# A change to a kernel

A Trainium2 kernel in Tile. Each change is traced through the code before it is run; then its result is given, and at the end why.

## The inputs

From the reference program:

~~~python
D_MODEL = 4096
BATCH = 1
SEQ = 256
DEPTH = 1
MIX_W = D_MODEL
HEAD_DIM = 128
ATTN_W = MIX_W // 2
CONV_W = MIX_W - ATTN_W
N_ATTN_HEADS = ATTN_W // HEAD_DIM
N_CONV_GROUPS = CONV_W // HEAD_DIM
BLOCK = 256
TOPK = 3
QCHUNK = 32
CONV_WIDTH = 3
NUM_BUCKETS = 32
MAX_DISTANCE = 128
EPS = 1e-6
PROJ_W = 4 * ATTN_W + 4 * CONV_W
kernel_name = "hymba_moba_shortconv_t5bias"
_drawn_inputs = setup_inputs
def setup_inputs(seed: int = 0) -> dict:
    key = jax.random.key(seed)
    ks = jax.random.split(key, 8)
    x = jax.random.normal(ks[0], (BATCH, SEQ, D_MODEL), jnp.float32)
    norm_gain = 1.0 + 0.02 * jax.random.normal(ks[1], (DEPTH, D_MODEL), jnp.float32)
    w_in = jax.random.normal(ks[2], (DEPTH, D_MODEL, PROJ_W), jnp.float32) * D_MODEL ** -0.5
    conv_w = jax.random.normal(ks[3], (DEPTH, CONV_WIDTH, CONV_W), jnp.float32) * CONV_WIDTH ** -0.5
    w_out = jax.random.normal(ks[4], (DEPTH, ATTN_W + CONV_W, D_MODEL), jnp.float32) * (ATTN_W + CONV_W) ** -0.5
    rel_bias = 0.5 * jax.random.normal(ks[5], (NUM_BUCKETS, N_ATTN_HEADS), jnp.float32)
    final_gain = 1.0 + 0.02 * jax.random.normal(ks[6], (D_MODEL,), jnp.float32)
    return {"x": x, "norm_gain": norm_gain, "w_in": w_in, "conv_w": conv_w,
            "w_out": w_out, "rel_bias": rel_bias, "final_gain": final_gain}
def setup_inputs(seed=0):
    import zlib
    import numpy as np
    out = dict(_drawn_inputs(seed))
    spreads = {}
    factors = {'norm_gain': 3.477, 'final_gain': 7.926, 'rel_bias': 5.913}
    for name, (base, spread) in spreads.items():
        noise = np.random.default_rng([zlib.crc32(name.encode()), seed]).standard_normal(out[name].shape)
        drawn = base * np.exp(spread * noise) if base else spread * noise
        out[name] = jnp.asarray(drawn.astype(out[name].dtype))
    for name, factor in factors.items():
        out[name] = (out[name] * factor).astype(out[name].dtype)
    return out
~~~

## The kernel

This version passes the check below.

~~~python
from contextlib import ExitStack
import numpy as np
import concourse.bass as bass
import concourse.tile as tile
from concourse import mybir
from concourse._compat import with_exitstack
from concourse.masks import make_identity
F32 = mybir.dt.float32
F32R = mybir.dt.float32r
BF16 = mybir.dt.bfloat16
AF = mybir.ActivationFunctionType
ALU = mybir.AluOpType
AX = mybir.AxisListType
P = 128
S = 256
D = 4096
KT = D // P
NQ = KT // 2
H = 16
HG = 4
NDP = 4
EPS = 1e-6
SCALE = 128 ** -0.5
MASKED = -1e30
B = 512
QUAD = 4 * B
WARM = 12
AHEAD = 2
RING = 3
SLOT = 4
LO = 4
HI = 2
AHEAD_HI = 8
LEAD = 2
KEPT = 13
BUCKETS = 32
COPIES = 32
EDGES = [16, 19, 21, 24, 27, 31, 35, 40, 46, 52, 59, 67, 77, 87, 99, 113]
SEVEN = frozenset((0, 2, 3, 5, 7, 8, 10, 12))
FIRST = (1, 3, 5, 7, 0, 9, 2, 11, 4, 8, 6, 10, 13, 12, 14, 15)
USUAL = (0, 1, 2, 3, 4, 5, 6, 7, 8, 9, 10, 11, 12, 13, 14, 15)
N_PAIRS = 16
PAIRS = [x for g in range(4) for x in (((0, 1), g), ((2, 3), g))]
PAIRS += [x for g in range(4) for x in (((4, 6), g), ((7, 5), g))]
ORDERS = [FIRST] + [USUAL] * (N_PAIRS - 1) + [FIRST] + [USUAL] * (NDP - 1)
SEVENS = [SEVEN] * (N_PAIRS + NDP)
SEVENS[0] = SEVENS[N_PAIRS] = SEVEN - {0, 2, 3, 5, 7}
SEVENS[1] = SEVEN - {0, 2, 3, 5}
SEVENS[N_PAIRS + 1] = SEVEN - {0, 2}
RAISE = {(1, 3): 7, (1, 5): 0, (1, 7): 2, (1, 9): 3, (1, 11): 5,
         (N_PAIRS, 6): 3, (N_PAIRS, 8): 5, (N_PAIRS, 11): 7, (N_PAIRS + 1, 5): 0, (N_PAIRS + 1, 7): 2}
M_AT = {(15, 3): 1, (15, 5): 3, (15, 7): 5, (15, 8): 7, (15, 9): 0, (15, 10): 9, (15, 11): 2,
        (15, 13): 11, (15, 14): 4, (15, 15): 8, (16, 0): 6, (16, 2): 10, (16, 3): 13, (16, 5): 12,
        (16, 7): 14, (16, 9): 15}
@with_exitstack
def hymba_layer(ctx: ExitStack, tc: tile.TileContext, xT, xres, gain, w, convw, wout,
                relb, onehot, fgain, out):
    nc = tc.nc
    PSUM = bass.MemoryType.PSUM
    ps_ = ctx.enter_context(tc.tile_pool(name="ps", bufs=1, space=PSUM))
    dram = ctx.enter_context(tc.tile_pool(name="dram", bufs=1, space=bass.MemoryType.DRAM))
    const = ctx.enter_context(tc.tile_pool(name="const", bufs=1, side="left"))
    g_sb = const.tile([P, KT], F32, name="g_sb")
    ident = const.tile([P, P], F32, name="ident")
    make_identity(nc, ident)
    rT = const.tile([P, 2], F32, name="rT")
    rQ = const.tile([P, 2], F32, name="rQ")
    cw = const.tile([P, 16, 3], F32, name="cw")
    sx = const.tile([P, 2, NDP], F32, name="sx")
    ss = const.tile([P, 2, 2 * NDP], F32, name="ss")
    const.tile([P, 8], F32, name="pad")
    bias_d = dram.tile([H, COPIES, 384], F32, name="bias_d")
    m_d = dram.tile([NQ, P, 4 * P], F32, name="m_d")
    kt = ctx.enter_context(tc.tile_pool(name="kt", bufs=1, side="left"))
    wp = ctx.enter_context(tc.tile_pool(name="wp", bufs=1, side="left"))
    ep = ctx.enter_context(tc.tile_pool(name="ep", bufs=1, side="left"))
    right = ExitStack()
    pool = right.enter_context(tc.tile_pool(name="attn", bufs=1, side="right"))
    cur = {"pool": pool}
    def bank(n):
        return ps_.tile([P, 512], F32, name=f"p{n}")
    zero = pool.tile([P, 512], BF16, name="zero", tag="qk", bufs=2)
    nc.vector.memset(zero, 0.0)
    warm = bank(1)
    for _ in range(WARM):
        nc.tensor.matmul(warm, zero[:, :P], zero, start=True, stop=True)
    spare = const.tile([P, 2], F32, name="spare")
    nc.scalar.copy(spare, zero[:, :2])
    A = {}
    def operands(q):
        A[q] = kt.tile([P, 7 if q in SEVEN else 4, 2, P], F32R, name=f"k{q}")
        return A[q]
    def sums_of(c):
        for dst, a, b, op in ((4, 0, 2, ALU.subtract), (5, 4, 1, ALU.subtract),
                              (6, 3, 5, ALU.add), (0, 1, 0, ALU.subtract)):
            nc.vector.tensor_tensor(c[:, dst], c[:, a], c[:, b], op)
    def parts(dst, c):
        nc.scalar.copy(dst[:, :, 0], c)
        nc.vector.tensor_tensor(dst[:, :, 1], c, dst[:, :, 0].bitcast(F32), ALU.subtract)
    def x_load(q):
        xr = pool.tile([P, 2, S], F32, name="xr", tag="pt", bufs=4)
        nc.sync.dma_start(xr, xT[q].rearrange("p (k t) -> p k t", k=2))
        return xr
    def x_scaled(q, xr):
        c = ep.tile([P, 8, P], F32, name="c", bufs=2)
        for j in range(2):
            nc.scalar.activation(c[:, 2 * j:2 * j + 2], xr[:, j].rearrange("p (a b) -> p a b", a=2),
                                 AF.Copy, scale=g_sb[:, 2 * q + j:2 * q + j + 1])
        return c
    def x_parts(q, xr):
        dst = operands(q)
        if q in SEVENS[0]:
            c = x_scaled(q, xr)
            sums_of(c)
            parts(dst, c[:, :7])
            return
        for j in range(2):
            d, xk = dst[:, 2 * j:2 * j + 2], xr[:, j].rearrange("p (a b) -> p a b", a=2)
            g = g_sb[:, 2 * q + j:2 * q + j + 1]
            nc.scalar.activation(d[:, :, 0], xk, AF.Copy, scale=g)
            nc.vector.scalar_tensor_tensor(d[:, :, 1], xk, g, d[:, :, 0].bitcast(F32),
                                           op0=ALU.mult, op1=ALU.subtract)
    def m_load(q):
        c = ep.tile([P, 8, P], F32, name="c", bufs=2)
        nc.sync.dma_start(c[:, :4], m_d[q].rearrange("p (a b) -> p a b", a=4))
        return c
    def m_parts(q, c):
        dst = operands(q)
        if q in SEVENS[N_PAIRS]:
            sums_of(c)
            parts(dst, c[:, :7])
        else:
            parts(dst[:, :4], c[:, :4])
    def made_up(q, c):
        sums_of(c)
        parts(A[q][:, 4:7], c[:, 4:7])
        parts(A[q][:, :1], c[:, :1])
    def squares(n):
        p, t = divmod(n, 2)
        xq = pool.tile([P, 2, B], F32, name="xq", tag="qk"[t]).rearrange("p n c -> p (n c)")
        nc.sync.dma_start(xq, xres[p][:, t * 2 * B:(t + 1) * 2 * B])
        nc.scalar.activation(xq, xq, AF.Square, accum_out=sx[:, t, p:p + 1])
    def rsqrt(dst, ps, n):
        v = const.tile([P, n], F32, name="rs_v", tag=f"rs_v{n}")
        s = const.tile([P, n], F32, name="rs_s", tag=f"rs_s{n}")
        nc.vector.tensor_scalar(v, ps, 1.0 / D, EPS, op0=ALU.mult, op1=ALU.add)
        nc.scalar.activation(s, v, AF.Sqrt)
        nc.vector.reciprocal(dst, s)
        nc.vector.tensor_tensor(s, dst, dst, ALU.mult)
        nc.vector.tensor_tensor(s, s, v, ALU.mult)
        nc.vector.tensor_scalar(s, s, -0.5, 1.5, op0=ALU.mult, op1=ALU.add)
        nc.vector.tensor_tensor(dst, dst, s, ALU.mult)
    def token_scale():
        s2 = const.tile([P, 2], F32, name="s2x")
        nc.vector.tensor_reduce(s2, sx, axis=AX.X, op=ALU.add)
        rsqrt(rT, s2, 2)
        nc.vector.tensor_scalar(rQ, rT, SCALE, None, op0=ALU.mult)
    def r_(t):
        return rT[:, t:t + 1]
    def bias_rows():
        tab = pool.tile([BUCKETS + 1, H], F32, name="tab", tag="lg", bufs=2)
        nc.vector.memset(tab, MASKED)
        nc.sync.dma_start(tab[:BUCKETS], relb)
        oh = pool.tile([BUCKETS + 1, 384], F32, name="oh", tag="bt", bufs=2)
        nc.sync.dma_start(oh, onehot)
        ps = bank(5)
        nc.tensor.matmul(ps[:H, :384], tab, oh, start=True, stop=True)
        row = pool.tile([H, 384], F32, name="row", tag="lg", bufs=2)
        nc.vector.tensor_copy(row, ps[:H, :384])
        return row
    def bias_store(row):
        nc.sync.dma_start(bias_d, row[:, None, :].to_broadcast([H, COPIES, 384]))
    V, Z, Q, K, QK, SM, PT, AM, BT, MT = [{} for _ in range(10)]
    def bias_load(h):
        if h >= H:
            return
        bt = BT[h] = pool.tile([P, 384], F32, name="bt", bufs=2)
        base = bias_d.offset + h * COPIES * 384
        for a in range(0, P, COPIES):
            for c0, c1, at in ((0, S, P - 1), (S, 384, S - 1)):
                nc.sync.dma_start(bt[a:a + COPIES, c0:c1],
                                  bass.AP(tensor=bias_d.tensor, offset=base + at - a,
                                          ap=[[383, COPIES], [1, c1 - c0]]))
    def turn(h, n):
        g, c = h // HG, (h % HG) * P
        ps = bank(n)
        for i, src in enumerate((Q, K)):
            for t in range(2):
                nc.tensor.transpose(ps[:, i * S + t * P:i * S + (t + 1) * P], src[g][:, t, c:c + P], ident)
        QK[h] = pool.tile([P, 512], F32, name="qk", bufs=2)
        nc.scalar.copy(QK[h], ps)
    def scores(h, n):
        qk, bt = QK.pop(h), BT.pop(h)
        ps = bank(n)
        nc.tensor.matmul(ps[:, :S], qk[:, P:S], qk[:, S:], start=True, stop=True)
        nc.tensor.matmul(ps[:, S:384], qk[:, :P], qk[:, S:384], start=True, stop=True)
        lg = pool.tile([P, 384], F32, name="lg", bufs=2)
        nc.vector.tensor_tensor(lg, ps[:, :384], bt, ALU.add)
        bias_load(h + 2)
        st = pool.tile([P, 6], F32, name="st", bufs=5)
        for i, (a, b) in enumerate(((0, S), (S, 384))):
            nc.vector.tensor_reduce(st[:, i:i + 1], lg[:, a:b], axis=AX.X, op=ALU.max, negate=True)
            nc.scalar.activation(lg[:, a:b], lg[:, a:b], AF.Exp, bias=st[:, i:i + 1],
                                 accum_out=st[:, 2 + i:3 + i])
        nc.vector.reciprocal(st[:, 4:6], st[:, 2:4])
        SM[h] = lg, st
    def probs(h, n):
        ps = bank(n)
        lg, st = SM[h]
        for j in range(3):
            nc.tensor.transpose(ps[:, j * P:(j + 1) * P], lg[:, j * P:(j + 1) * P], ident)
        PT[h] = pool.tile([P, 2 * S], F32, name="pt", bufs=4)[:, :384]
        nc.scalar.copy(PT[h], ps[:, :384])
    def values(h, n):
        g, c = h // HG, (h % HG) * P
        v, pt = V[g][:, :, c:c + P], PT.pop(h)
        st = SM.pop(h)[1]
        ps = bank(n)
        nc.tensor.matmul(ps[:, :P], pt[:, S:], v[:, 0], start=True, stop=True)
        nc.tensor.matmul(ps[:, P:S], pt[:, :P], v[:, 0], start=True, stop=False)
        nc.tensor.matmul(ps[:, P:S], pt[:, P:S], v[:, 1], start=False, stop=True)
        AM[h] = pool.tile([P, 2, P], F32, name="am", bufs=2)
        for t in range(2):
            nc.vector.scalar_tensor_tensor(AM[h][:, t], ps[:, t * P:(t + 1) * P], st[:, 5 - t:6 - t],
                                           Z[g][:, t, c:c + P], op0=ALU.mult, op1=ALU.mult)
    def m_tile(k):
        if k % 2 == 0:
            if k < H:
                t = ep.tile([P, 8, P], F32, name="c", bufs=2)[:, :4].rearrange("p (k a) c -> p k (a c)", k=2)
            else:
                t = cur["pool"].tile([P, 2, S], F32, name="mt", bufs=2)
            MT[k // 2] = t
        return MT[k // 2][:, k % 2]
    def m_store(k):
        if k % 2:
            nc.sync.dma_start(m_d[k // 2], MT.pop(k // 2).rearrange("p k t -> p (k t)"))
    def mixed(h, n):
        am = AM.pop(h)
        ps = bank(n)
        for t in range(2):
            nc.tensor.transpose(ps[:, t * P:(t + 1) * P], am[:, t], ident)
        nc.scalar.copy(m_tile(h), ps[:, :S])
        m_store(h)
    cv = {}
    right2 = ExitStack()
    def open_conv():
        right.close()
        cur["pool"] = right2.enter_context(tc.tile_pool(name="conv", bufs=1, side="right"))
        nc.sync.dma_start(cw, convw)
    def conv(k, n):
        j = (k % 4) * P
        s, b = cv["s"][:, :, j:j + P], cv["b"][:, :, j:j + P]
        ps = bank(n)
        for t in range(2):
            nc.tensor.transpose(ps[:, t * P:(t + 1) * P], s[:, t], ident)
        for t in range(2):
            nc.tensor.transpose(ps[:, S + t * P:S + (t + 1) * P], b[:, t], ident)
        y = cur["pool"].tile([P, S], F32, name="y", bufs=2)
        nc.scalar.activation(y, ps[:, :S], AF.Copy, scale=cw[:, k, 2:3])
        for i in (1, 2):
            nc.vector.scalar_tensor_tensor(y[:, i:], ps[:, :S - i], cw[:, k, 2 - i:3 - i], y[:, i:],
                                           op0=ALU.mult, op1=ALU.add)
        nc.vector.tensor_tensor(m_tile(16 + k), ps[:, S:], y, ALU.mult)
        m_store(16 + k)
    ENDS = ((3, 1, 1, "v"), (2, 1, 0, "e"), (4, 0, 0, "u"), (8, 0, 1, "w"))
    def early(acc):
        e, v, u, w_ = (ep.tile([P, B], F32, name=f"e{i}") for i in range(4))
        nc.scalar.copy(e, acc[1])
        nc.vector.tensor_tensor(v, acc[6], e, ALU.add)
        nc.vector.tensor_tensor(u, acc[7], v, ALU.add)
        nc.vector.tensor_tensor(v, acc[5], v, ALU.subtract)
        nc.vector.tensor_tensor(w_, acc[5], u, ALU.subtract)
        return {"e": e, "v": v, "u": u, "w": w_}
    def scaled(es, rows):
        for _, t, n, name in ENDS:
            nc.scalar.activation(es[name], es[name], AF.Copy, scale=rows[n][:, t:t + 1])
    def scaled(e, r):
        nc.scalar.activation(e, e, AF.Copy, scale=r)
    def two_done(dsts, rows):
        acc, es = cur["acc"], cur["es"]
        for b_, t, n, name in ENDS:
            nc.vector.scalar_tensor_tensor(dsts[n][:, t], acc[b_], rows[n][:, t:t + 1], es[name],
                                           op0=ALU.mult, op1=ALU.add)
    def qk_end(g):
        Q[g], K[g] = (pool.tile([P, 2, B], F32, name=x) for x in "qk")
        two_done((Q[g], K[g]), (rQ, rT))
    def vz_end(g):
        V[g], Z[g] = (pool.tile([P, 2, B], F32, name=x, tag=y) for x, y in ("vq", "zk"))
        two_done((V[g], Z[g]), (rT, rT))
        nc.scalar.activation(Z[g], Z[g], AF.Silu)
    def hc_end(g):
        if g == 0:
            open_conv()
        h, s = cur["pool"].tile([P, 2, B], F32, name="ch", tag="hz"), cur["pool"].tile([P, 2, B], F32, name="s")
        cv["s"] = s
        two_done((h, s), (rT, rT))
        nc.vector.tensor_tensor(s, s, h, ALU.mult)
    def zb_end(g):
        z, b = cur["pool"].tile([P, 2, B], F32, name="cz", tag="hz"), cur["pool"].tile([P, 2, B], F32, name="b")
        cv["b"] = b
        two_done((z, b), (rT, rT))
        nc.scalar.activation(z, z, AF.Silu)
        nc.vector.tensor_tensor(b, b, z, ALU.mult)
    fin = {}
    def open_out():
        right2.close()
        fin["pool"] = ctx.enter_context(tc.tile_pool(name="fin", bufs=1, side="right"))
        fin["hg"] = fin["pool"].tile([P, 2, D], F32, name="hg")
        out_load(0)
    def out_load(p):
        nc.sync.dma_start(fin["hg"][:, :, 2 * p * B:2 * (p + 1) * B], xres[p].rearrange("p (t f) -> p t f", t=2))
    def gain_load(p):
        gf = fin["gf"] = ep.tile([P, 8, P], F32, name="c", bufs=2).rearrange("p n c -> p (n c)")
        nc.sync.dma_start(gf, bass.AP(tensor=fgain.tensor, offset=fgain.offset + p * 2 * B,
                                      ap=[[0, P], [1, 2 * B]]))
    def row_of(p, t, n):
        c = 2 * p + n
        return fin["hg"][:, t, c * B:(c + 1) * B]
    def out_early(p, acc):
        v, u = (ep.tile([P, B], F32, name=f"e{i}") for i in range(2))
        x11, x12, x21, x22 = row_of(p, 1, 0), row_of(p, 1, 1), row_of(p, 0, 0), row_of(p, 0, 1)
        nc.scalar.copy(v, acc[1])
        nc.vector.tensor_tensor(x11, x11, v, ALU.add)
        nc.vector.tensor_tensor(v, acc[6], v, ALU.add)
        nc.vector.tensor_tensor(u, acc[7], v, ALU.add)
        nc.vector.tensor_tensor(v, acc[5], v, ALU.subtract)
        nc.vector.tensor_tensor(x12, x12, v, ALU.add)
        nc.vector.tensor_tensor(x21, x21, u, ALU.add)
        nc.vector.tensor_tensor(u, acc[5], u, ALU.subtract)
        nc.vector.tensor_tensor(x22, x22, u, ALU.add)
        gain_load(p)
    def out_end(p, ts=(1, 0), accs=(2, 3, 4, 8)):
        for b_, t, n, _ in ENDS:
            if t not in ts or b_ not in accs:
                continue
            hh = row_of(p, t, n)
            nc.vector.tensor_tensor(hh, cur["acc"][b_], hh, ALU.add)
            sq = ep.tile([P, B], F32, name=f"e{2 + n}")
            nc.scalar.activation(sq, hh, AF.Square, accum_out=ss[:, t, 2 * p + n:2 * p + n + 1])
            nc.vector.tensor_tensor(hh, hh, fin["gf"][:, n * B:(n + 1) * B], ALU.mult)
    def finish(t):
        s2 = const.tile([P, 1], F32, name="s2", bufs=2)
        nc.vector.tensor_reduce(s2, ss[:, t], axis=AX.X, op=ALU.add)
        rf = const.tile([P, 1], F32, name="rf", bufs=2)
        rsqrt(rf, s2, 1)
        for n, (a, b) in enumerate(((0, 512), (512, 1024), (1024, 2048), (2048, 3072), (3072, 4096))):
            row = fin["hg"][:, t, a:b]
            if n == 2:
                nc.scalar.activation(row, row, AF.Copy, scale=rf)
            else:
                nc.vector.tensor_scalar(row, row, rf, None, op0=ALU.mult)
            nc.sync.dma_start(out[t * P:(t + 1) * P, a:b], row)
    quads = [(p, i, q) for p, order in enumerate(ORDERS) for i, q in enumerate(order)]
    raws, xrs, halves, sums, kept_at = {}, {}, {}, {}, []
    def load(n):
        if n >= len(quads):
            return
        p, i, q = quads[n]
        raw = raws[n] = wp.tile([P, QUAD], F32, name="raw", bufs=AHEAD + 1)
        src = w[n] if n < w.shape[0] else wout[n - w.shape[0]]
        if p == 0:
            if i == 0:
                nc.scalar.dma_start(g_sb, gain)
                xr = xrs[q] = pool.tile([P, 2, S], F32, name="xr", tag="pt", bufs=4)
                for j, engine in enumerate((nc.sync, nc.scalar)):
                    engine.dma_start(xr[:, j], xT[q][:, j * S:(j + 1) * S])
            else:
                xrs[q] = x_load(q)
        if n < LEAD:
            for j in range(4):
                nc.sync.dma_start(raw[:, j * B:(j + 1) * B], src[:, j * B:(j + 1) * B])
        else:
            nc.sync.dma_start(raw, src)
    def units_of(n):
        p, i, q = quads[n]
        if q in SEVENS[p]:
            return [(n, "raw", 1, (((1, 1),), ((6, 3),), ((3, 2),))),
                    (n, "sum", 0, (((4, 5),), ((0, 7),))),
                    (n, "sum", 2, (((5, 6),), ((2, 4),)))]
        a, b = (((1, 3), (0, 8)), ((1, 2), (0, 4))), (((3, 3), (2, 8)), ((3, 2), (2, 4)))
        if n < LEAD or p == N_PAIRS + NDP - 1 and i >= KEPT:
            return [(n, "raw", 0, a), (n, "raw", 2, b)]
        return [(n, "raw", 0, a + b)]
    units = [u for n in range(len(quads)) for u in units_of(n)]
    def split(u):
        n, kind, at, products = units[u]
        first = u == 0 or units[u - 1][0] != n
        p, i, q = quads[n]
        if first:
            load(n + AHEAD)
            if p == 0:
                x_parts(q, xrs.pop(q))
            if q in SEVENS[p]:
                raw = raws[n].rearrange("p (b c) -> p b c", b=4)
                t = sums[n] = wp.tile([P, 4, B], F32, name="sum")
                nc.vector.tensor_tensor(t[:, :2], raw[:, 1:3], raw[:, :1].to_broadcast([P, 2, B]), ALU.add)
                nc.vector.tensor_tensor(t[:, 2], t[:, 0], raw[:, 2], ALU.add)
                nc.vector.tensor_tensor(t[:, 3], t[:, 2], raw[:, 3], ALU.add)
        src = raws[n] if kind == "raw" else sums[n].rearrange("p b c -> p (b c)")
        m = len(products) * B
        src = src[:, at * B:at * B + m]
        if p == N_PAIRS + NDP - 1 and i >= KEPT:
            spot = USUAL[2 * len(kept_at):]
            kept_at.append(u)
            hi, lo = (kt.tile([P, 7 if k in SEVEN else 4, 2, P], F32R, name=f"k{k}")
                      .rearrange("p n h c -> p (n h c)") for k in spot[:2])
        else:
            hi = wp.tile([P, SLOT * B], F32R, name="hi", bufs=RING)
            lo = wp.tile([P, SLOT * B], F32R, name="lo", bufs=RING)
        step = B if n < LEAD else m if m < 4 * B else LO * B
        for a in range(0, m, step):
            half = step if step < 2 * HI * B else HI * B
            for b in range(a, a + step, half):
                nc.scalar.copy(hi[:, b:b + half], src[:, b:b + half])
            c = slice(a, a + step)
            nc.vector.tensor_tensor(lo[:, c], src[:, c], hi[:, c].bitcast(F32), ALU.subtract)
        halves[u] = hi, lo
    def tasks_of(p):
        t = {}
        def put(at, f, *a):
            t.setdefault(at, []).append((f, a))
        if p < 8 and p % 2:
            for j, (at, banks) in enumerate(zip(((4, 7, 14), (6, 10, 17), (9, 13, 20), (12, 16, 23)),
                                                ((1, 7, 5), (6, 1, 6), (5, 7, 7), (6, 1, 5)))):
                for f, a_, n in zip((turn, scores, probs), at, banks):
                    put(a_, f, p // 2 * HG + j, n)
        elif 2 <= p <= 8:
            for j, (at, banks) in enumerate(zip(((4, 8), (8, 12), (12, 16), (16, 20)),
                                                ((1, 7), (6, 5), (1, 7), (6, 5)))):
                for f, a_, n in zip((values, mixed), at, banks):
                    put(a_, f, (p - 2) // 2 * HG + j, n)
        elif p == N_PAIRS + 1:
            put(8, nc.scalar.activation, spare[:, :1], ss[:, 0, :1], AF.Sqrt)
        elif p in (10, 12, 14):
            for j in range(4):
                put(4 + 5 * j, conv, (p - 10) // 2 * 4 + j, (1, 6, 7, 5)[j])
        return t
    ENDERS = ([x for g in range(4) for x in ((qk_end, g), (vz_end, g))]
              + [x for g in range(4) for x in ((hc_end, g), (zb_end, g))])
    m_order = list(M_AT.values())
    m_raw = {}
    acc = {}
    for n in range(AHEAD):
        load(n)
    split(0)
    split(1)
    last_seven = [max(i for i, q in enumerate(o) if q in SEVENS[p]) for p, o in enumerate(ORDERS)]
    plan = {}
    for u, (n, kind, at, products) in enumerate(units):
        for pr in products:
            for a_, b_ in pr:
                plan.setdefault((quads[n][0], b_), []).append((u, a_))
    first_of = {pb: x[0] for pb, x in plan.items()}
    last_of = {pb: x[-1] for pb, x in plan.items()}
    def block(u, hi, lo, b0, a_, b_, what="hl"):
        p, i, q = quads[units[u][0]]
        h_, l_ = hi[:, b0 * B:(b0 + 1) * B], lo[:, b0 * B:(b0 + 1) * B]
        s0, s1 = first_of[p, b_] == (u, a_), last_of[p, b_] == (u, a_)
        if s0 and "h" in what:
            acc[b_] = bank(b_)
        a, b = A[q][:, a_, 0], A[q][:, a_, 1]
        if "h" in what:
            nc.tensor.matmul(acc[b_], a, h_, start=s0, stop=False)
            nc.tensor.matmul(acc[b_], b, h_, start=False, stop=False)
        if "l" in what:
            nc.tensor.matmul(acc[b_], a, l_, start=False, stop=s1)
    behind, tasks, kept, raised = None, {}, [], {}
    for u, (n, kind, at, products) in enumerate(units):
        p, i, q = quads[n]
        if u + 2 < len(units):
            split(u + 2)
        start_of_quad = u == 0 or units[u - 1][0] != n
        end_of_quad = u + 1 == len(units) or units[u + 1][0] != n
        if start_of_quad and i == 0:
            behind, tasks = None, {}
            if p == N_PAIRS:
                behind = 0
                tasks = {5 + 5 * j: [(conv, (12 + j, (1, 6, 7, 5)[j]))] for j in range(4)}
                tasks[22] = [(open_out, ())]
            elif p > N_PAIRS:
                out_load(p - N_PAIRS)
        hi, lo = halves.pop(u)
        late = u in kept_at
        if late:
            kept.append((u, hi, lo, products))
        todo = [(b0, a_, b_) for b0, pr in enumerate(products) for a_, b_ in pr
                if not (late and b_ in (3, 2))]
        g = AHEAD_HI if len(products) > 2 and not late else 1
        for j0 in range(0, len(todo), g):
            for x in todo[j0:j0 + g] if g > 1 else ():
                block(u, hi, lo, *x, what="h")
            for x in todo[j0:j0 + g]:
                block(u, hi, lo, *x, what="l" if g > 1 else "hl")
                if behind is not None:
                    behind += 1
                    for f, args in tasks.pop(behind, []):
                        f(*args)
        if not end_of_quad:
            continue
        if p == 0:
            if 4 <= i < 4 + 2 * NDP:
                squares(i - 4)
            if i == 0:
                row = bias_rows()
            if i == 12:
                token_scale()
        if p == 1 and i in (0, 4, 5):
            if i:
                bias_load(i - 4)
            else:
                bias_store(row)
        if i == last_seven[p]:
            assert not tasks
            behind, tasks = 0, tasks_of(p)
            if p < N_PAIRS:
                es = cur["es"] = early(acc)
                rows = (rQ if p < 8 and p % 2 == 0 else rT, rT)
                for j, (_, t, c, name) in enumerate(ENDS):
                    tasks.setdefault(5 + 3 * j, []).append((scaled, (es[name], rows[c][:, t:t + 1])))
            else:
                out_early(p - N_PAIRS, acc)
        if (p, i) in M_AT:
            if not m_raw:
                m_raw[M_AT[p, i]] = m_load(M_AT[p, i])
            at = m_order.pop(0)
            assert at == M_AT[p, i]
            m_parts(at, m_raw.pop(at))
            if m_order:
                m_raw[m_order[0]] = m_load(m_order[0])
        if (p, i + 1) in RAISE:
            q = RAISE[p, i + 1]
            raised[q] = x_load(q) if p < N_PAIRS else m_load(q)
        if (p, i) in RAISE:
            q = RAISE[p, i]
            made_up(q, x_scaled(q, raised.pop(q)) if p < N_PAIRS else raised.pop(q))
        if i == NQ - 1:
            assert not tasks, (p, tasks)
            cur["acc"] = dict(acc)
            if p < N_PAIRS:
                ENDERS[p][0](ENDERS[p][1])
            elif p < N_PAIRS + NDP - 1:
                out_end(p - N_PAIRS)
    out_end(NDP - 1, (0,))
    finish(0)
    for acc_ in (3, 2):
        for u, hi, lo, products in kept:
            for b0, pr in enumerate(products):
                for a_, b_ in pr:
                    if b_ == acc_:
                        block(u, hi, lo, b0, a_, b_)
        out_end(NDP - 1, (1,), (acc_,))
    finish(1)
_OUTS = [((S, D), "float32")]
def _layout(x, norm_gain, w_in, conv_w, w_out, rel_bias, final_gain):
    def blocks(src, order, c1, c2):
        b1, b2 = src[:, :, c1:c1 + B], src[:, :, c2:c2 + B]
        return [np.concatenate((b2[2 * q], b1[2 * q], b2[2 * q + 1], b1[2 * q + 1]), axis=1) for q in order]
    w = w_in[0].reshape(KT, P, 4 * 4096)
    w_quads = []
    for p, ((c1, c2), g) in enumerate(PAIRS):
        w_quads += blocks(w, ORDERS[p], c1 * 2048 + g * B, c2 * 2048 + g * B)
    w_quads = np.stack(w_quads)
    wo = w_out[0].reshape(KT, P, D)
    wo_quads = []
    for p in range(NDP):
        wo_quads += blocks(wo, ORDERS[N_PAIRS + p], 2 * p * B, (2 * p + 1) * B)
    wo_quads = np.stack(wo_quads)
    dist = 255 - np.arange(384)
    bucket = np.where(dist < 0, BUCKETS,
                      np.where(dist < 16, dist, 15 + np.searchsorted(EDGES, dist, side="right")))
    onehot = (bucket[None, :] == np.arange(BUCKETS + 1)[:, None]).astype(np.float32)
    return {
        "xT": x[0].T.reshape(NQ, 2, P, S).transpose(0, 2, 1, 3).reshape(NQ, P, 2 * S),
        "xres": x[0].reshape(2, P, NDP, 2 * B).transpose(2, 1, 0, 3).reshape(NDP, P, 4 * B),
        "gain": norm_gain[0].reshape(KT, P).T,
        "w": w_quads,
        "convw": conv_w[0].reshape(3, 16, P).transpose(2, 1, 0),
        "wout": wo_quads,
        "relb": rel_bias,
        "onehot": onehot,
        "fgain": final_gain,
    }
def kernel(**inputs):
    import concourse.bacc as _bacc
    from concourse.bass_utils import run_bass_kernel_spmd as _run
    laid = _layout(**{k: np.asarray(v) for k, v in inputs.items()})
    nc = _bacc.Bacc("TRN2", target_bir_lowering=False, num_devices=1,
                    dynamic_dma_scratch_size=1024)
    arrays, args = {}, []
    for name, a in laid.items():
        a = np.ascontiguousarray(a)
        arrays[f"in_{name}_dram"] = a
        args.append(nc.dram_tensor(f"in_{name}_dram", a.shape, mybir.dt.from_np(a.dtype),
                                   kind="ExternalInput").ap())
    for i, (shape, dtype) in enumerate(_OUTS):
        dt = mybir.dt.from_np(np.dtype(dtype))
        args.append(nc.dram_tensor(f"out_{i}_dram", shape, dt, kind="ExternalOutput").ap())
    with tile.TileContext(nc) as tc:
        hymba_layer(tc, *args)
    r = _run(nc, [arrays], core_ids=[0])
    return r.results[0]["out_0_dram"][None]
~~~

## The check

Each version is built for the chip and then run in the instruction-level simulator with its race detector on. The run must end, and the outputs must be finite and agree with the reference within bounds. A version can fail by a data race, a semaphore race, a deadlock, NaN or inf, wrong values, a read of memory that it has not written, or a refusal by the build. The simulator fills memory that was never written with NaN and refuses most reads of bytes that still belong to an earlier tile. Tile gives a tile its slot at its first write; tiles of one tag take their slots in the order in which the code first writes them, while other ready work may be reordered; a deadlock over slots is found when the kernel is built. The race detector takes semaphore waits and drains, with what follows from them, as order. Queue order serves between TensorE's matmuls and transposes, except in the row-tile case below; on another engine it does not order a compute instruction's write after an earlier compute instruction's read, whatever the distance. It also counts as data races, when nothing orders them, two engines on one PSUM bank and 32-partition quadrant, reads included; two matmuls from different row tiles of one tiling mode into one bank and quadrant; and two Pool instructions in which different Q7 cores both read or both write the same 16 partitions, the cores being counted from each operand's start partition. A wait on an engine's compute instruction covers its earlier compute instructions. Most reads of SBUF or PSUM bytes last written under another tensor's name are refused, padding included.

## Change 1, to the kernel above

~~~diff
--- before.py
+++ after.py
@@ -24,34 +24,52 @@
 MASKED = -1e30
 B = 512
 QUAD = 4 * B
-WARM = 12
+WARM = 10
+PRE_FROM = 2
+T1S = 4
+T1_AT = 30
 AHEAD = 2
+PATS = {"7": "PSPSPSPSPSPSPSPP", "8": "PSPSSPSPSSPSPSPP", "n": "PSPSPSPSSPSPSPSP",
+        "9": "PSSPSSPSPSSPSSPP", "m": "PSSPSPSSPSPSSPSP",  "e": "PSPSPSPSPSPSSPPP"}
+KIND = "01999999" "9m9m9m9m" "077e"
 RING = 3
 SLOT = 4
 LO = 4
 HI = 2
+OUT_AT = (12, 18, 20, 26, 30, 40)
+TS = (5, 7, 9, 11)
 AHEAD_HI = 8
 LEAD = 2
 KEPT = 13
 BUCKETS = 32
 COPIES = 32
 EDGES = [16, 19, 21, 24, 27, 31, 35, 40, 46, 52, 59, 67, 77, 87, 99, 113]
-SEVEN = frozenset((0, 2, 3, 5, 7, 8, 10, 12))
-FIRST = (1, 3, 5, 7, 0, 9, 2, 11, 4, 8, 6, 10, 13, 12, 14, 15)
-USUAL = (0, 1, 2, 3, 4, 5, 6, 7, 8, 9, 10, 11, 12, 13, 14, 15)
+SEVEN = (0, 2, 4, 6, 8, 10, 12, 14, 11)
+EIGHT = (1, 3, 5, 7, 9, 13, 15)
+FIRST0 = (1, 3, 5, 7, 0, 9, 2, 8, 4, 10, 6, 12, 11, 14, 13, 15)
+FIRST = (1, 3, 5, 7, 0, 9, 2, 8, 4, 10, 6, 12, 11, 14, 13, 15)
+SECOND = (0, 1, 2, 4, 3, 6, 5, 8, 7, 10, 9, 12, 11, 14, 13, 15)
+SWAP = {1: 2, 2: 1, 3: 5, 5: 3, 4: 6, 6: 4, 7: 8, 8: 7}
 N_PAIRS = 16
 PAIRS = [x for g in range(4) for x in (((0, 1), g), ((2, 3), g))]
 PAIRS += [x for g in range(4) for x in (((4, 6), g), ((7, 5), g))]
-ORDERS = [FIRST] + [USUAL] * (N_PAIRS - 1) + [FIRST] + [USUAL] * (NDP - 1)
-SEVENS = [SEVEN] * (N_PAIRS + NDP)
-SEVENS[0] = SEVENS[N_PAIRS] = SEVEN - {0, 2, 3, 5, 7}
-SEVENS[1] = SEVEN - {0, 2, 3, 5}
-SEVENS[N_PAIRS + 1] = SEVEN - {0, 2}
-RAISE = {(1, 3): 7, (1, 5): 0, (1, 7): 2, (1, 9): 3, (1, 11): 5,
-         (N_PAIRS, 6): 3, (N_PAIRS, 8): 5, (N_PAIRS, 11): 7, (N_PAIRS + 1, 5): 0, (N_PAIRS + 1, 7): 2}
+def in_order(pattern, seven, eight):
+    a, b = iter(seven), iter(eight)
+    return tuple(next(a) if x == "S" else next(b) for x in pattern)
+def of(pattern):
+    n = pattern.count("S")
+    return in_order(pattern, SEVEN[:n], EIGHT + SEVEN[n:]), set(SEVEN[:n])
+ORDERS, SEVENS = zip(*([(FIRST0, {8, 10, 12, 14}), (SECOND, {4, 6, 8, 10, 12, 14})]
+                       + [of(PATS[k]) for k in KIND[2:N_PAIRS]]
+                       + [(FIRST, {8, 10, 12, 14})] + [of(PATS[k]) for k in KIND[N_PAIRS + 1:]]))
+BOTH = {q for q in range(NQ) for a, b in ((0, N_PAIRS), (N_PAIRS, N_PAIRS + NDP)) for p in range(a, b)
+        if q in SEVENS[p] and any(q not in SEVENS[x] for x in range(p, b))}
+SIZES = [8 if q in BOTH else 7 if any(q in x for x in SEVENS) else 4 for q in range(NQ)]
+RAISE = {(1, 1): 4, (1, 3): 6, (1, 11): 0, (1, 12): 2, (1, 13): 11,
+         (N_PAIRS, 6): 0, (N_PAIRS, 8): 2, (N_PAIRS, 10): 4, (N_PAIRS, 12): 6}
 M_AT = {(15, 3): 1, (15, 5): 3, (15, 7): 5, (15, 8): 7, (15, 9): 0, (15, 10): 9, (15, 11): 2,
-        (15, 13): 11, (15, 14): 4, (15, 15): 8, (16, 0): 6, (16, 2): 10, (16, 3): 13, (16, 5): 12,
-        (16, 7): 14, (16, 9): 15}
+        (15, 13): 8, (15, 14): 4, (15, 15): 10, (16, 0): 6, (16, 2): 12, (16, 3): 11, (16, 5): 14,
+        (16, 7): 13, (16, 9): 15}
 @with_exitstack
 def hymba_layer(ctx: ExitStack, tc: tile.TileContext, xT, xres, gain, w, convw, wout,
                 relb, onehot, fgain, out):
@@ -67,7 +85,7 @@
     rQ = const.tile([P, 2], F32, name="rQ")
     cw = const.tile([P, 16, 3], F32, name="cw")
     sx = const.tile([P, 2, NDP], F32, name="sx")
-    ss = const.tile([P, 2, 2 * NDP], F32, name="ss")
+    ss = const.tile([P, 2, NDP + 1], F32, name="ss")
     const.tile([P, 8], F32, name="pad")
     bias_d = dram.tile([H, COPIES, 384], F32, name="bias_d")
     m_d = dram.tile([NQ, P, 4 * P], F32, name="m_d")
@@ -76,9 +94,9 @@
     ep = ctx.enter_context(tc.tile_pool(name="ep", bufs=1, side="left"))
     right = ExitStack()
     pool = right.enter_context(tc.tile_pool(name="attn", bufs=1, side="right"))
-    cur = {"pool": pool}
+    cur = {"pool": pool, "p": 0}
     def bank(n):
-        return ps_.tile([P, 512], F32, name=f"p{n}")
+        return ps_.tile([P, 512], F32, name=f"p{SWAP[n] if cur['p'] % 2 else n}")
     zero = pool.tile([P, 512], BF16, name="zero", tag="qk", bufs=2)
     nc.vector.memset(zero, 0.0)
     warm = bank(1)
@@ -87,12 +105,14 @@
     spare = const.tile([P, 2], F32, name="spare")
     nc.scalar.copy(spare, zero[:, :2])
     A = {}
+    def g_at(q):
+        return 7 if q in BOTH else 0
     def operands(q):
-        A[q] = kt.tile([P, 7 if q in SEVEN else 4, 2, P], F32R, name=f"k{q}")
+        A[q] = kt.tile([P, SIZES[q], 2, P], F32R, name=f"k{q}")
         return A[q]
-    def sums_of(c):
-        for dst, a, b, op in ((4, 0, 2, ALU.subtract), (5, 4, 1, ALU.subtract),
-                              (6, 3, 5, ALU.add), (0, 1, 0, ALU.subtract)):
+    def sums_of(q, c):
+        for dst, a, b, op in ((4, 0, 2, ALU.add), (5, 4, 1, ALU.subtract),
+                              (6, 3, 5, ALU.subtract), (g_at(q), 0, 1, ALU.subtract)):
             nc.vector.tensor_tensor(c[:, dst], c[:, a], c[:, b], op)
     def parts(dst, c):
         nc.scalar.copy(dst[:, :, 0], c)
@@ -111,8 +131,8 @@
         dst = operands(q)
         if q in SEVENS[0]:
             c = x_scaled(q, xr)
-            sums_of(c)
-            parts(dst, c[:, :7])
+            sums_of(q, c)
+            parts(dst, c[:, :SIZES[q]])
             return
         for j in range(2):
             d, xk = dst[:, 2 * j:2 * j + 2], xr[:, j].rearrange("p (a b) -> p a b", a=2)
@@ -127,14 +147,14 @@
     def m_parts(q, c):
         dst = operands(q)
         if q in SEVENS[N_PAIRS]:
-            sums_of(c)
-            parts(dst, c[:, :7])
+            sums_of(q, c)
+            parts(dst, c[:, :SIZES[q]])
         else:
             parts(dst[:, :4], c[:, :4])
     def made_up(q, c):
-        sums_of(c)
+        sums_of(q, c)
         parts(A[q][:, 4:7], c[:, 4:7])
-        parts(A[q][:, :1], c[:, :1])
+        parts(A[q][:, g_at(q):g_at(q) + 1], c[:, g_at(q):g_at(q) + 1])
     def squares(n):
         p, t = divmod(n, 2)
         xq = pool.tile([P, 2, B], F32, name="xq", tag="qk"[t]).rearrange("p n c -> p (n c)")
@@ -146,8 +166,9 @@
         nc.vector.tensor_scalar(v, ps, 1.0 / D, EPS, op0=ALU.mult, op1=ALU.add)
         nc.scalar.activation(s, v, AF.Sqrt)
         nc.vector.reciprocal(dst, s)
-        nc.vector.tensor_tensor(s, dst, dst, ALU.mult)
-        nc.vector.tensor_tensor(s, s, v, ALU.mult)
+        for i in range(n):
+            nc.vector.scalar_tensor_tensor(s[:, i:i + 1], dst[:, i:i + 1], v[:, i:i + 1], dst[:, i:i + 1],
+                                           op0=ALU.mult, op1=ALU.mult)
         nc.vector.tensor_scalar(s, s, -0.5, 1.5, op0=ALU.mult, op1=ALU.add)
         nc.vector.tensor_tensor(dst, dst, s, ALU.mult)
     def token_scale():
@@ -255,31 +276,27 @@
             nc.tensor.transpose(ps[:, t * P:(t + 1) * P], s[:, t], ident)
         for t in range(2):
             nc.tensor.transpose(ps[:, S + t * P:S + (t + 1) * P], b[:, t], ident)
-        y = cur["pool"].tile([P, S], F32, name="y", bufs=2)
+        y = cur["pool"].tile([P, S], F32, name="y", bufs=4)
         nc.scalar.activation(y, ps[:, :S], AF.Copy, scale=cw[:, k, 2:3])
         for i in (1, 2):
             nc.vector.scalar_tensor_tensor(y[:, i:], ps[:, :S - i], cw[:, k, 2 - i:3 - i], y[:, i:],
                                            op0=ALU.mult, op1=ALU.add)
         nc.vector.tensor_tensor(m_tile(16 + k), ps[:, S:], y, ALU.mult)
         m_store(16 + k)
-    ENDS = ((3, 1, 1, "v"), (2, 1, 0, "e"), (4, 0, 0, "u"), (8, 0, 1, "w"))
+    ENDS = ((3, 1, 1), (2, 1, 0), (4, 0, 0), (8, 0, 1))
     def early(acc):
-        e, v, u, w_ = (ep.tile([P, B], F32, name=f"e{i}") for i in range(4))
-        nc.scalar.copy(e, acc[1])
-        nc.vector.tensor_tensor(v, acc[6], e, ALU.add)
-        nc.vector.tensor_tensor(u, acc[7], v, ALU.add)
-        nc.vector.tensor_tensor(v, acc[5], v, ALU.subtract)
-        nc.vector.tensor_tensor(w_, acc[5], u, ALU.subtract)
-        return {"e": e, "v": v, "u": u, "w": w_}
-    def scaled(es, rows):
-        for _, t, n, name in ENDS:
-            nc.scalar.activation(es[name], es[name], AF.Copy, scale=rows[n][:, t:t + 1])
+        es = cur["es"] = ep.tile([P, 4, B], F32, name="es")
+        nc.scalar.copy(es[:, 0], acc[1])
+        nc.vector.tensor_tensor(es[:, 1], acc[6], es[:, 0], ALU.add)
+        nc.vector.tensor_tensor(es[:, 2], acc[7], es[:, 1], ALU.add)
+        nc.vector.tensor_tensor(es[:, 1::2], acc[5][:, None, :].to_broadcast([P, 2, B]), es[:, 1:3], ALU.subtract)
+    def part(t, n):
+        return cur["es"][:, 2 * (1 - t) + n]
     def scaled(e, r):
         nc.scalar.activation(e, e, AF.Copy, scale=r)
     def two_done(dsts, rows):
-        acc, es = cur["acc"], cur["es"]
-        for b_, t, n, name in ENDS:
-            nc.vector.scalar_tensor_tensor(dsts[n][:, t], acc[b_], rows[n][:, t:t + 1], es[name],
+        for b_, t, n in ENDS:
+            nc.vector.scalar_tensor_tensor(dsts[n][:, t], cur["acc"][b_], rows[n][:, t:t + 1], part(t, n),
                                            op0=ALU.mult, op1=ALU.add)
     def qk_end(g):
         Q[g], K[g] = (pool.tile([P, 2, B], F32, name=x) for x in "qk")
@@ -313,31 +330,31 @@
         gf = fin["gf"] = ep.tile([P, 8, P], F32, name="c", bufs=2).rearrange("p n c -> p (n c)")
         nc.sync.dma_start(gf, bass.AP(tensor=fgain.tensor, offset=fgain.offset + p * 2 * B,
                                       ap=[[0, P], [1, 2 * B]]))
-    def row_of(p, t, n):
-        c = 2 * p + n
-        return fin["hg"][:, t, c * B:(c + 1) * B]
+    def row_of(p, t):
+        return fin["hg"][:, t, 2 * p * B:2 * (p + 1) * B]
+    def pair_of(t):
+        return cur["es"][:, 2 * (1 - t):2 * (2 - t)].rearrange("p n c -> p (n c)")
     def out_early(p, acc):
-        v, u = (ep.tile([P, B], F32, name=f"e{i}") for i in range(2))
-        x11, x12, x21, x22 = row_of(p, 1, 0), row_of(p, 1, 1), row_of(p, 0, 0), row_of(p, 0, 1)
-        nc.scalar.copy(v, acc[1])
-        nc.vector.tensor_tensor(x11, x11, v, ALU.add)
-        nc.vector.tensor_tensor(v, acc[6], v, ALU.add)
-        nc.vector.tensor_tensor(u, acc[7], v, ALU.add)
-        nc.vector.tensor_tensor(v, acc[5], v, ALU.subtract)
-        nc.vector.tensor_tensor(x12, x12, v, ALU.add)
-        nc.vector.tensor_tensor(x21, x21, u, ALU.add)
-        nc.vector.tensor_tensor(u, acc[5], u, ALU.subtract)
-        nc.vector.tensor_tensor(x22, x22, u, ALU.add)
+        early(acc)
+        if p == NDP - 1:
+            for t in (0, 1):
+                added(p, t)
         gain_load(p)
-    def out_end(p, ts=(1, 0), accs=(2, 3, 4, 8)):
-        for b_, t, n, _ in ENDS:
-            if t not in ts or b_ not in accs:
-                continue
-            hh = row_of(p, t, n)
-            nc.vector.tensor_tensor(hh, cur["acc"][b_], hh, ALU.add)
-            sq = ep.tile([P, B], F32, name=f"e{2 + n}")
-            nc.scalar.activation(sq, hh, AF.Square, accum_out=ss[:, t, 2 * p + n:2 * p + n + 1])
-            nc.vector.tensor_tensor(hh, hh, fin["gf"][:, n * B:(n + 1) * B], ALU.mult)
+    def out_end(p):
+        for b_, t, n in ENDS:
+            nc.vector.tensor_tensor(part(t, n), cur["acc"][b_], part(t, n), ALU.add)
+    def added(p, t):
+        nc.vector.tensor_tensor(row_of(p, t), row_of(p, t), pair_of(t), ALU.add)
+    def squared(p, t):
+        nc.scalar.activation(pair_of(t), row_of(p, t), AF.Square, accum_out=ss[:, t, p:p + 1])
+    def gained(p, t):
+        nc.vector.tensor_tensor(row_of(p, t), row_of(p, t), fin["gf"], ALU.mult)
+    def last_end(t, accs):
+        for b_, t_, n in ENDS:
+            if t_ == t and b_ in accs:
+                row = row_of(NDP - 1, t)[:, n * B:(n + 1) * B]
+                nc.vector.tensor_tensor(row, cur["acc"][b_], row, ALU.add)
+                nc.scalar.activation(part(t, n), row, AF.Square, accum_out=ss[:, t, NDP - 1 + n:NDP + n])
     def finish(t):
         s2 = const.tile([P, 1], F32, name="s2", bufs=2)
         nc.vector.tensor_reduce(s2, ss[:, t], axis=AX.X, op=ALU.add)
@@ -347,36 +364,53 @@
             row = fin["hg"][:, t, a:b]
             if n == 2:
                 nc.scalar.activation(row, row, AF.Copy, scale=rf)
+            elif n == 4:
+                nc.vector.scalar_tensor_tensor(row, row, rf, fin["gf"], op0=ALU.mult, op1=ALU.mult)
             else:
                 nc.vector.tensor_scalar(row, row, rf, None, op0=ALU.mult)
             nc.sync.dma_start(out[t * P:(t + 1) * P, a:b], row)
     quads = [(p, i, q) for p, order in enumerate(ORDERS) for i, q in enumerate(order)]
     raws, xrs, halves, sums, kept_at = {}, {}, {}, {}, []
+    PRE = [n for n, (p, i, q) in enumerate(quads) if q in SEVENS[p] and p >= PRE_FROM]
+    t1_d = dram.tile([T1S, P, B], F32, name="t1_d")
+    t1s, t1_next = {}, [0]
+    def source(n):
+        return w[n] if n < w.shape[0] else wout[n - w.shape[0]]
+    def first_sum(n):
+        t1 = t1s[n] = t1_d[PRE.index(n) % T1S]
+        nc.sync.dma_start(t1, source(n)[:, :B])
+        nc.gpsimd.dma_start(t1, source(n)[:, B:2 * B], accum_op=ALU.add)
     def load(n):
         if n >= len(quads):
             return
         p, i, q = quads[n]
         raw = raws[n] = wp.tile([P, QUAD], F32, name="raw", bufs=AHEAD + 1)
-        src = w[n] if n < w.shape[0] else wout[n - w.shape[0]]
+        src = source(n)
         if p == 0:
             if i == 0:
                 nc.scalar.dma_start(g_sb, gain)
                 xr = xrs[q] = pool.tile([P, 2, S], F32, name="xr", tag="pt", bufs=4)
-                for j, engine in enumerate((nc.sync, nc.scalar)):
-                    engine.dma_start(xr[:, j], xT[q][:, j * S:(j + 1) * S])
+                nc.scalar.dma_start(xr[:, 1], xT[q][:, S:])
             else:
                 xrs[q] = x_load(q)
         if n < LEAD:
             for j in range(4):
                 nc.sync.dma_start(raw[:, j * B:(j + 1) * B], src[:, j * B:(j + 1) * B])
+                if n == 0 and j == 0:
+                    nc.sync.dma_start(xrs[q][:, 0], xT[q][:, :S])
+        elif n in PRE:
+            nc.sync.dma_start(raw[:, :B], t1s.pop(n))
+            nc.sync.dma_start(raw[:, B:], src[:, B:])
         else:
             nc.sync.dma_start(raw, src)
+        if n >= T1_AT and len(t1s) < T1S - 1 and t1_next[0] < len(PRE):
+            first_sum(PRE[t1_next[0]])
+            t1_next[0] += 1
     def units_of(n):
         p, i, q = quads[n]
         if q in SEVENS[p]:
-            return [(n, "raw", 1, (((1, 1),), ((6, 3),), ((3, 2),))),
-                    (n, "sum", 0, (((4, 5),), ((0, 7),))),
-                    (n, "sum", 2, (((5, 6),), ((2, 4),)))]
+            return [(n, "raw", 0, (((4, 5),), ((1, 1),), ((6, 3),), ((3, 2),))),
+                    (n, "sum", 0, (((5, 6),), ((g_at(q), 7),), ((2, 4),)))]
         a, b = (((1, 3), (0, 8)), ((1, 2), (0, 4))), (((3, 3), (2, 8)), ((3, 2), (2, 4)))
         if n < LEAD or p == N_PAIRS + NDP - 1 and i >= KEPT:
             return [(n, "raw", 0, a), (n, "raw", 2, b)]
@@ -392,17 +426,19 @@
                 x_parts(q, xrs.pop(q))
             if q in SEVENS[p]:
                 raw = raws[n].rearrange("p (b c) -> p b c", b=4)
-                t = sums[n] = wp.tile([P, 4, B], F32, name="sum")
-                nc.vector.tensor_tensor(t[:, :2], raw[:, 1:3], raw[:, :1].to_broadcast([P, 2, B]), ALU.add)
-                nc.vector.tensor_tensor(t[:, 2], t[:, 0], raw[:, 2], ALU.add)
-                nc.vector.tensor_tensor(t[:, 3], t[:, 2], raw[:, 3], ALU.add)
+                k = sum(x in SEVENS[p] for x in ORDERS[p][:i])
+                t = sums[n] = (cur["pool"] if k % 2 and p < N_PAIRS else wp).tile([P, 3, B], F32, name="sum")
+                if n not in PRE:
+                    nc.vector.tensor_tensor(raw[:, 0], raw[:, 0], raw[:, 1], ALU.add)
+                nc.vector.tensor_tensor(t[:, 0], raw[:, 0], raw[:, 2], ALU.subtract)
+                nc.vector.tensor_tensor(t[:, 1:], raw[:, 1::2], t[:, :1].to_broadcast([P, 2, B]), ALU.subtract)
         src = raws[n] if kind == "raw" else sums[n].rearrange("p b c -> p (b c)")
         m = len(products) * B
         src = src[:, at * B:at * B + m]
         if p == N_PAIRS + NDP - 1 and i >= KEPT:
-            spot = USUAL[2 * len(kept_at):]
+            spot = ORDERS[p][2 * len(kept_at):]
             kept_at.append(u)
-            hi, lo = (kt.tile([P, 7 if k in SEVEN else 4, 2, P], F32R, name=f"k{k}")
+            hi, lo = (kt.tile([P, SIZES[k], 2, P], F32R, name=f"k{k}")
                       .rearrange("p n h c -> p (n h c)") for k in spot[:2])
         else:
             hi = wp.tile([P, SLOT * B], F32R, name="hi", bufs=RING)
@@ -420,21 +456,35 @@
         def put(at, f, *a):
             t.setdefault(at, []).append((f, a))
         if p < 8 and p % 2:
-            for j, (at, banks) in enumerate(zip(((4, 7, 14), (6, 10, 17), (9, 13, 20), (12, 16, 23)),
-                                                ((1, 7, 5), (6, 1, 6), (5, 7, 7), (6, 1, 5)))):
-                for f, a_, n in zip((turn, scores, probs), at, banks):
-                    put(a_, f, p // 2 * HG + j, n)
+            for at, f, j, n in ((4, turn, 0, 1), (5, turn, 1, 6), (6, scores, 0, 7), (8, scores, 1, 5),
+                                (9, turn, 2, 1), (11, probs, 0, 6), (12, turn, 3, 7), (13, scores, 2, 5),
+                                (14, probs, 1, 1), (15, scores, 3, 6)):
+                put(at, f, p // 2 * HG + j, n)
         elif 2 <= p <= 8:
-            for j, (at, banks) in enumerate(zip(((4, 8), (8, 12), (12, 16), (16, 20)),
-                                                ((1, 7), (6, 5), (1, 7), (6, 5)))):
+            for j, (at, banks) in enumerate(zip(((4, 8), (6, 10), (8, 12), (11, 14)),
+                                                ((1, 7), (6, 1), (5, 5), (7, 6)))):
                 for f, a_, n in zip((values, mixed), at, banks):
                     put(a_, f, (p - 2) // 2 * HG + j, n)
         elif p == N_PAIRS + 1:
-            put(8, nc.scalar.activation, spare[:, :1], ss[:, 0, :1], AF.Sqrt)
+            put(8, root_table)
         elif p in (10, 12, 14):
             for j in range(4):
-                put(4 + 5 * j, conv, (p - 10) // 2 * 4 + j, (1, 6, 7, 5)[j])
+                put(4 + 3 * j, conv, (p - 10) // 2 * 4 + j, (7, 5, 1, 6)[j])
         return t
+    def heads_of(p):
+        if p <= 8 and p % 2 == 0 and p:
+            return {6: [(probs, (p // 2 * HG - 2, 1))], 7: [(probs, (p // 2 * HG - 1, 6))]}
+        if p == N_PAIRS:
+            t = {6 + 5 * j: [(conv, (12 + j, (1, 6, 7, 5)[j]))] for j in range(4)}
+            t[23] = [(open_out, ())]
+            return t
+        if p > N_PAIRS:
+            return {OUT_AT[j]: [(f, (p - N_PAIRS - 1, t))] for j, (f, t) in
+                    enumerate((f, t) for f in (added, squared, gained) for t in (1, 0))}
+        return {}
+    def root_table():
+        nc.scalar.activation(spare[:, :1], cur["es"][:, 0, :1], AF.Square)
+        nc.scalar.activation(spare[:, 1:], spare[:, :1], AF.Sqrt)
     ENDERS = ([x for g in range(4) for x in ((qk_end, g), (vz_end, g))]
               + [x for g in range(4) for x in ((hc_end, g), (zb_end, g))])
     m_order = list(M_AT.values())
@@ -467,17 +517,15 @@
     behind, tasks, kept, raised = None, {}, [], {}
     for u, (n, kind, at, products) in enumerate(units):
         p, i, q = quads[n]
-        if u + 2 < len(units):
-            split(u + 2)
+        cur["p"] = p
         start_of_quad = u == 0 or units[u - 1][0] != n
         end_of_quad = u + 1 == len(units) or units[u + 1][0] != n
+        early_now = end_of_quad and i == last_seven[p]
+        if u + 2 < len(units) and not early_now:
+            split(u + 2)
         if start_of_quad and i == 0:
-            behind, tasks = None, {}
-            if p == N_PAIRS:
-                behind = 0
-                tasks = {5 + 5 * j: [(conv, (12 + j, (1, 6, 7, 5)[j]))] for j in range(4)}
-                tasks[22] = [(open_out, ())]
-            elif p > N_PAIRS:
+            behind, tasks = 0, heads_of(p)
+            if p > N_PAIRS:
                 out_load(p - N_PAIRS)
         hi, lo = halves.pop(u)
         late = u in kept_at
@@ -513,12 +561,13 @@
             assert not tasks
             behind, tasks = 0, tasks_of(p)
             if p < N_PAIRS:
-                es = cur["es"] = early(acc)
+                early(acc)
                 rows = (rQ if p < 8 and p % 2 == 0 else rT, rT)
-                for j, (_, t, c, name) in enumerate(ENDS):
-                    tasks.setdefault(5 + 3 * j, []).append((scaled, (es[name], rows[c][:, t:t + 1])))
+                for j, (_, t, c) in enumerate(ENDS):
+                    tasks.setdefault(TS[j] if i < NQ - 2 else 4 + j, []).append((scaled, (part(t, c), rows[c][:, t:t + 1])))
             else:
                 out_early(p - N_PAIRS, acc)
+            split(u + 2)
         if (p, i) in M_AT:
             if not m_raw:
                 m_raw[M_AT[p, i]] = m_load(M_AT[p, i])
@@ -540,7 +589,7 @@
                 ENDERS[p][0](ENDERS[p][1])
             elif p < N_PAIRS + NDP - 1:
                 out_end(p - N_PAIRS)
-    out_end(NDP - 1, (0,))
+    last_end(0, (4, 8))
     finish(0)
     for acc_ in (3, 2):
         for u, hi, lo, products in kept:
@@ -548,7 +597,7 @@
                 for a_, b_ in pr:
                     if b_ == acc_:
                         block(u, hi, lo, b0, a_, b_)
-        out_end(NDP - 1, (1,), (acc_,))
+        last_end(1, (acc_,))
     finish(1)
 _OUTS = [((S, D), "float32")]
 def _layout(x, norm_gain, w_in, conv_w, w_out, rel_bias, final_gain):
~~~

### Trace

1. Inventory, hunk by hunk.
- Constants: new pass orders and seven-product sets, `BOTH`, `SIZES`, `RAISE`, `M_AT`, and a bank `SWAP` on odd passes.
- `ss` goes from 8 to 5 columns per token half.
- `sums_of` takes new signs, `operands`, `x_parts`, `m_parts` and `made_up` change with it, and one tile gets an eighth block.
- `rsqrt` fuses two products. `y` goes to 4 buffers.
- `e0..e3` become one tile `es`. The output tail is split into `added`, `squared`, `gained` and `last_end`; `finish` applies the last gain.
- A DRAM tile `t1_d` is filled by a sync DMA and a Pool accumulating DMA; `load` reads it.
- `sum` shrinks to 3 blocks and alternates between `wp` and `cur["pool"]`.
- Tasks are re-timed, `heads_of` is added, and one `split` is delayed behind `early`.

2. Orders and sets. Kind `9` has S at 1,2,4,5,7,9,10,12,13 (nine) and seven P. Kind `m` has nine S, the last at 14. Kinds `7` and `e` have seven S, last at 13 and 12. Pass 16 has sevens {8,10,12,14} and passes 17 to 19 drop 14, so `BOTH` = {14}. Its block 0 must survive, and `g_at(14)` = 7 leaves it alone. Block 7 exists because `SIZES[14]` = 8, and `sums_of` writes 4, 5, 6 and 7 before `parts` reads `c[:, :8]`. Every other seven overwrites block 0 only once all its later passes are sevens.

3. Raises. Pass 1 runs 0,1,2,4,3,6,5,8,...: q=4 is raised after i=1 and used at i=3; q=6 is raised after 3 and used at 5. Operands 0, 2 and 11 are raised after 11, 12 and 13, past their uses at 0, 2 and 12. Pass 16 raises 0, 2, 4 and 6 after i=6, 8, 10 and 12; their uses as eights are at 4, 6, 8 and 10. These close.

4. `M_AT`. Pass 15 runs 1,0,2,3,4,5,6,8,7,10,9,12,14,13,11,15. Is an operand replaced before its last use? 7 is at 8 and replaced at the end of 8; 9 is at 10, replaced at 10; 8 is at 7, replaced at 13; 10 is at 9, replaced at 15. In pass 16, 12 arrives after i=2 for use at 11, and 15 after 9 for 15. The load of `m_d[14]` follows (16,3), 32 products in; conv 12 and 13 are at 6 and 11. `m_d[15]` is loaded after 64 products; conv 15 is at 21. Closed.

5. Algebra. With c0=X(t0,k0), c1=X(t1,k0), c2=X(t0,k1), c3=X(t1,k1), raw is (r0,r1,r2,r3)=(n1k0,n0k0,n1k1,n0k1). The sums are s4=c0+c2, s5=s4-c1, s6=c3-s5, g=c0-c1. On the weight side: r0+r1, t0=r0+r1-r2, t1=r1-t0=r2-r0, t2=r3-t0. This is Winograd's form with column n0 negated: acc1=-P1, acc2=-P2, acc3=P3, acc4=P4, acc5=P5, acc6=-P6, acc7=-P7. The t1 row needs acc1+acc2 and acc5-(acc1+acc6)+acc3. The t0 row needs (acc1+acc6+acc7)+acc4 and acc5-(acc1+acc6+acc7). `es` slots 0,1,2,3 hold exactly these early parts, and `part(t, n)` maps (1,0),(1,1),(0,0),(0,1) to 0,1,2,3.

6. The overlapping write `es[:, 1::2]` from `es[:, 1:3]`: slot 1 is rewritten in place, and slot 3 is written from slot 2. No element is written before it is read. The Trainium skill's "VectorE: DVE Perf Modes" gives `tensor_tensor` no two-port mode, so no second half runs ahead. One input is PSUM, one SBUF: legal.

7. Banks. After an even pass the finals sit on p2,p3,p4,p8 and p1,p5,p6,p7 are free. The odd pass maps 2,3,4,8 to p1,p5,p6,p7, so its eights start at once; 1,5,6,7 wait for `two_done`, already emitted. Heads `probs` at 6 and 7 use logical 1 and 6; the first seven opens those after product 8. Pass 16's conv ends at 21, and its first seven comes after 56. Kept groups in 3 and 2 began long before. Closed.

8. Task room. Last seven at 13 leaves 16 products; the latest task is 15. Kind `m` leaves 8; its tasks are at 4 to 7. Heads up to 40 precede last seven at 12 or 13. `lg` (2 slots): probs 0 at 11 frees one for scores 2 at 13, probs 1 at 14 for scores 3 at 15. `st` holds four of five. `am`: mixed 0 is put before values 2 at tick 8. `c` holds at most one `m_raw` and one raised tile.

9. Pool close. Could a pass-9 sum sit in the closed attn pool? Before `hc_end(0)`, the split reaches quad 1 of pass 9, whose k=0 gives `wp`; quad 2 (k=1) is split after the switch. In pass 16 all sums are in `wp`. Kept units take `ORDERS[19]` positions 0 to 11, each consumed, with at least 1024 elements. The delayed `split(u + 2)` still precedes `halves.pop`.

10. DRAM sums. `load(30)`, `load(31)`, `load(32)` start quads 33, 34 and 36. `load(33)` pops 33 and starts 37. Until `PRE` is exhausted each pop is followed by one start, so three stay pending until then and no key is missing. The copy, the accumulate and the read touch the same range of one tracked tile. The Trainium skill's "DMA: Bandwidth & Descriptors" permits accumulation only from GpSimd, which is used, and demands the earlier DMA's semaphore, which a tracked write after write supplies. Destination elements are unique.

11. Output tail. `squared` fills `ss` columns 0 to 2 in passes 17 to 19; `last_end` fills 3 and 4. Each `gained` precedes the next `gain_load`; columns 3072 to 4096 get theirs in `finish`. Pass 19 adds `es` in `out_early`, then the accumulators. `root_table` reads the written `es`.

12. Space, in bytes. kt: (8+56+28)·1024 = 94208. wp: 3·8192·3+6144 = 79872. ep: 8192+8192 = 16384. attn, where `("vq", "zk")` unpacks to tags `q` and `k`: qk 4096, pt 8192, q and k 8192, lg 3072, bt 3072, am 2048, st 160, sum 6144 = 34976. const: about 1344. Total 226784. Trn2 has 229376; less 1024 of scratch leaves 228352, about 1.5 KiB spare. Conv (26 KiB) and hg (32 KiB) are below attn. Any further reserve by the builder is not printed.

13. Weighing. No certain fault is found. The riskiest new access is the Pool accumulate into `t1_d`, closed by tracking on that tile between `nc.sync.dma_start(t1, ...)` and `accum_op=ALU.add`. Next is the narrow space total. The forecast is a pass, with a build refusal as the leading alternative.

Verdict before the run: it passes the check (chance of passing: 80 in 100).

### Result

The version passed the check.

## Why change 1 passed

A near version read memory that it had not written, or went out of bounds:

~~~text
RuntimeError: Attempt to read data for sbuf tensor k11_10457 (id: 1436) accessed memory that's potentially conflicting with
  - k11_642 (line 111, id: 107)
~~~

From that version to this one:

~~~diff
--- before.py
+++ after.py
@@ -69,6 +69,6 @@
          (N_PAIRS, 6): 0, (N_PAIRS, 8): 2, (N_PAIRS, 10): 4, (N_PAIRS, 12): 6}
 M_AT = {(15, 3): 1, (15, 5): 3, (15, 7): 5, (15, 8): 7, (15, 9): 0, (15, 10): 9, (15, 11): 2,
-        (15, 13): 11, (15, 14): 4, (15, 15): 8, (16, 0): 6, (16, 2): 10, (16, 3): 13, (16, 5): 12,
-        (16, 7): 14, (16, 9): 15}
+        (15, 13): 8, (15, 14): 4, (15, 15): 10, (16, 0): 6, (16, 2): 12, (16, 3): 11, (16, 5): 14,
+        (16, 7): 13, (16, 9): 15}
 @with_exitstack
 def hymba_layer(ctx: ExitStack, tc: tile.TileContext, xT, xres, gain, w, convw, wout,
~~~

`M_AT` was the place most likely to break. Rule, from the check's statement and the message: most reads of SBUF or PSUM bytes last written under another tensor's name are refused. `m_parts` calls `operands(q)`, which rebinds `A[q]` to a fresh tile, and for a `q` outside `SEVENS[N_PAIRS]` it writes only `dst[:, :4]`.

Pass 15 is kind `m` and runs 1,0,2,3,4,5,6,8,7,10,9,12,14,13,11,15. Operand 11 is a seven there, used at i=14. The near version had `(15, 13): 11`, so at i=14 the pass-15 products `(4, 5)`, `(5, 6)` and `(6, 3)` read blocks 4, 5 and 6 of the new `k11_10457`. Pass 16's sevens are {8, 10, 12, 14}, so those blocks were never written under that name; the bytes still belonged to `k11_642`, as the message says. Blocks 0 to 3 would already have held mixed values.

Here `(15, 13): 8` replaces an operand used at i=7, and `(16, 3): 11` comes after 11's last use and before its pass-16 use at i=12. Each other `M_AT` entry likewise falls at or after its operand's last pass-15 use and before its pass-16 use. Operand 11 is an eight from pass 16 on, so four blocks suffice.

On a chip. No chip run of this version is shown, and a pass in the simulator leaves that open.

The trace in hindsight. Step 4 decided it: it asked whether an operand is replaced before its last use and wrote out pass 15's order. It tested 7, 8, 9, 10, 12 and 15 by name but never 11, the one the near version broke on, though its printed order puts 11 at i=14.

Step 4 is false in "`m_d[15]` is loaded after 64 products": pass 16's quads 0 to 6 are eights and quad 7 is a seven, so 63. Conv 15 at 21 still comes first.

The result settles step 12's doubt about space: the build accepted the total. Step 10's tracking of `t1_d` rested on the builder's behaviour; the run raised no race there.

To carry over. When pass orders and the table that replaces resident operands change together, check each entry against that operand's last use in the old pass, and check that the new tile writes every block its remaining uses read.
